# A change to a kernel

A Trainium2 kernel in Tile. Each change is traced through the code before it is run; then its result is given, and at the end why.

## The inputs

From the reference program:

~~~python
D_MODEL = 2048
BATCH = 1
SEQ = 512
DEPTH = 2
DEC_BATCH = 8
DEC_SEQ = 1
PAST_LEN = 2048
PAGE_SIZE = 128
ATT_WIDTH = D_MODEL // 2
RWKV_WIDTH = D_MODEL - ATT_WIDTH
HEAD_DIM = 64
N_Q_HEADS = ATT_WIDTH // HEAD_DIM
N_KV_HEADS = 4
GQA_GROUP = N_Q_HEADS // N_KV_HEADS
KV_WIDTH = N_KV_HEADS * HEAD_DIM
WINDOW = 128
BLOCK = WINDOW
ROT_DIM = HEAD_DIM // 4
ROPE_THETA = 500000.0
RW_HEAD = 64
RW_HEADS = RWKV_WIDTH // RW_HEAD
DECAY_LORA = 64
ICLR_LORA = 64
NORM_EPS = 1e-5
GN_EPS = 64e-5
NEG_BIG = -1e30
Q_OFF = 0
KA_OFF = Q_OFF + ATT_WIDTH
VA_OFF = KA_OFF + KV_WIDTH
R_OFF = VA_OFF + KV_WIDTH
KR_OFF = R_OFF + RWKV_WIDTH
VR_OFF = KR_OFF + RWKV_WIDTH
WD_OFF = VR_OFF + RWKV_WIDTH
AD_OFF = WD_OFF + DECAY_LORA
GA_OFF = AD_OFF + ICLR_LORA
GR_OFF = GA_OFF + ATT_WIDTH
IN_WIDTH = GR_OFF + RWKV_WIDTH
SHIFT_DIM = GA_OFF - R_OFF
kernel_name = "hymba_swa_sink_rwkv7_adaln_step"
_drawn_inputs = setup_inputs
def setup_inputs(seed: int = 0) -> dict:
    key = jax.random.key(seed)
    ks = jax.random.split(key, 25)
    f32 = jnp.float32
    def nrm(k, shape, s):
        return jax.random.normal(k, shape, f32) * s
    return {
        "x_prompt": nrm(ks[0], (BATCH, SEQ, D_MODEL), 1.0),
        "x_sample": nrm(ks[1], (DEC_BATCH, DEC_SEQ, D_MODEL), 1.0),
        "cache_k": nrm(ks[2], (DEPTH, DEC_BATCH, WINDOW, N_KV_HEADS, HEAD_DIM), 1.0),
        "cache_v": nrm(ks[3], (DEPTH, DEC_BATCH, WINDOW, N_KV_HEADS, HEAD_DIM), 1.0),
        "state_wkv": nrm(ks[4], (DEPTH, DEC_BATCH, RW_HEADS, RW_HEAD, RW_HEAD), 1.0),
        "state_shift": nrm(ks[5], (DEPTH, DEC_BATCH, SHIFT_DIM), 1.0),
        "c_prompt": nrm(ks[6], (BATCH, D_MODEL), 1.0),
        "c_sample": nrm(ks[7], (DEC_BATCH, D_MODEL), 1.0),
        "norm_g": 1.0 + nrm(ks[8], (DEPTH, D_MODEL), 0.01),
        "w_ada": nrm(ks[9], (DEPTH, D_MODEL, 3 * D_MODEL), 0.5 * D_MODEL ** -0.5),
        "b_ada": nrm(ks[10], (DEPTH, 3 * D_MODEL), 0.01),
        "w_in": nrm(ks[11], (DEPTH, D_MODEL, IN_WIDTH), D_MODEL ** -0.5),
        "mu_shift": jax.random.uniform(ks[12], (DEPTH, SHIFT_DIM), f32),
        "w0": nrm(ks[13], (DEPTH, RWKV_WIDTH), 0.5),
        "w_decay": nrm(ks[14], (DEPTH, DECAY_LORA, RWKV_WIDTH), 0.1),
        "a0": nrm(ks[15], (DEPTH, RWKV_WIDTH), 0.1),
        "w_iclr": nrm(ks[16], (DEPTH, ICLR_LORA, RWKV_WIDTH), 0.1),
        "k_k": 1.0 + nrm(ks[17], (DEPTH, RWKV_WIDTH), 0.1),
        "k_a": 1.0 + nrm(ks[18], (DEPTH, RWKV_WIDTH), 0.1),
        "r_k": nrm(ks[19], (DEPTH, RW_HEADS, RW_HEAD), 0.1),
        "ln_w": 1.0 + nrm(ks[20], (DEPTH, RWKV_WIDTH), 0.1),
        "ln_b": nrm(ks[21], (DEPTH, RWKV_WIDTH), 0.01),
        "sinks": nrm(ks[22], (DEPTH, N_Q_HEADS), 0.5),
        "w_out": nrm(ks[23], (DEPTH, D_MODEL, D_MODEL), D_MODEL ** -0.5),
        "final_g": 1.0 + nrm(ks[24], (D_MODEL,), 0.01),
    }
def setup_inputs(seed=0):
    import zlib
    import numpy as np
    out = dict(_drawn_inputs(seed))
    spreads = {}
    factors = {'norm_g': 4.019, 'ln_w': 2.931, 'ln_b': 21.444, 'sinks': 30.631, 'final_g': 31.186}
    for name, (base, spread) in spreads.items():
        noise = np.random.default_rng([zlib.crc32(name.encode()), seed]).standard_normal(out[name].shape)
        drawn = base * np.exp(spread * noise) if base else spread * noise
        out[name] = __import__('jax').numpy.asarray(drawn.astype(out[name].dtype))
    for name, factor in factors.items():
        out[name] = (out[name] * factor).astype(out[name].dtype)
    return out
~~~

## The kernel

This version passes the check below. Parts that the changes do not touch are left out, as marked.

~~~python
from contextlib import ExitStack
import numpy as np
import concourse.bass as bass
import concourse.tile as tile
from concourse import mybir
from concourse._compat import with_exitstack
F32 = mybir.dt.float32
F32R = mybir.dt.float32r
AF = mybir.ActivationFunctionType
ALU = mybir.AluOpType
AX = mybir.AxisListType
PSUM = bass.MemoryType.PSUM
DRAM = bass.MemoryType.DRAM
L = 2
D = 2048
KT = 16
T = 512
B = 8
N = T + B
NH = N // 2
SHT = 25
EPS = 1e-5
GN_EPS = 64e-5
NW2 = 68
RAWS = 4
DEC = float(np.exp(-0.5))
T_LORA = 0
T_R, T_KR, T_VR = 1, 2, 3
T_K = 25
T_V = 27
T_Q = 29
T_GR = 37
T_GA = 45
NT = 53
P_MU = 0
P_KK = 25
P_KA = 33
P_RK = 41
P_W0 = 49
P_A0 = 57
P_LNW = 65
P_LNB = 73
P_NG = 81
P_BADA = 97
P_SINK = 145
P_SINKS = 161
NP = 162
C_ID = 0
C_WM = 128
C_AM = 256
C_SEL = 512
C_ID64 = 640
C_ZM = 704
C_RST = 712
C_RC = C_RST + N
C_RS = C_RC + N
C_IDX = C_RS + N
NC = C_IDX + 256
C_BONES = NC
C_CMAT = NC + 128
C_ROT = NC + 256
KO = [8, 9, 10, 11, 12, 13, 14, 15, 0, 1, 2, 3, 4, 5, 6, 7]
EARLY = 3
RELOAD = 4
QA = 5
QS = [(P, m) for P in range(2) for m in range(4)]
def _order():
    o = [("L",)] + [("P", 0, i) for i in range(3)] + [("R", p) for p in range(4)]
    between = [("R", p) for p in range(4, 8)] + [("A", i) for i in range(EARLY)]
    for p in range(1, 8):
        o += [("P", p, i) for i in range(3)] + [between[p - 1]]
    o += [("K", 0), ("V", 0), ("K", 1), ("V", 1)]
    for i, q in enumerate(QS):
        o.append(("Q",) + q)
        if i == QA:
            o.append(("A", EARLY))
    o += [("A", i) for i in range(EARLY + 1, 8)]
    return o
ORDER = _order()
SIDE = 1
DIST = 8
SEQ = 14
ELT = 4
LOG = 30
INV = 95
DEPTH = 3
RMS = 24
NR = 4
GATEGAP = 48
ADAGAP = 40
ADQ = 3
FIRST = 6
LEAD = 14
LEADGAP = 7
W = [0, 0, 8, 8, 12, 12, 12, 24, 8, 12, 4, 16, 4, 4, 30, 4, 4, 4, 4, 4, 4, 4, 8, 8, 8, 6, 24, 24, 95, 8, 4, 4, 14, 14, 14, 12, 12, 16, 30, 8, 12, 12, 4, 20, 12, 30, 8, 30, 8, 12, 4, 8, 20, 8, 12, 12, 12, 4, 8, 30, 24, 8, 12, 12, 8, 8, 8, 4, 16, 8, 30, 4, 12, 7, 4, 8, 12, 6, 12, 6]
class Side:
    def __init__(self):
        self.active = []
        self.count = 0
        self.last = 0
    def add(self, gen):
        self.active.append([self.count, gen])
        return self.active[-1]
    def run(self, item):
        try:
            w = next(item[1])
        except StopIteration:
            self.active.remove(item)
            return
        item[0] = self.count + (w or DIST)
    def tick(self):
        self.count += 1
        if self.count - self.last < SIDE or not self.active:
            return
        item = min(self.active, key=lambda x: x[0])
        if item[0] <= self.count:
            self.last = self.count
            self.run(item)
    def drain(self, until=None):
        while self.active and not (until and until()):
            item = min(self.active, key=lambda x: x[0])
            self.count = max(self.count, item[0])
            self.run(item)
@with_exitstack
def body(ctx, tc, xt, ct, consts, pars, wada, win, wout, lora, sst, swkv, ck, cv, cvn, fing,
         o_y, o_kp, o_vp, o_sp, o_sh, o_ks, o_vs, o_vn, o_ss):
    nc = tc.nc
    ve, se, ge, pe, sy = nc.vector, nc.scalar, nc.gpsimd, nc.tensor, nc.sync
    cpool = ctx.enter_context(tc.tile_pool(name="const", bufs=1))
    wp = ctx.enter_context(tc.tile_pool(name="wp", bufs=4))
    lay = ctx.enter_context(tc.tile_pool(name="lay", bufs=1))
    wk = ctx.enter_context(tc.tile_pool(name="wk", bufs=1))
    sm = ctx.enter_context(tc.tile_pool(name="sm", bufs=4))
    accp = ctx.enter_context(tc.tile_pool(name="accp", bufs=2, space=PSUM))
    psp = ctx.enter_context(tc.tile_pool(name="psp", bufs=4, space=PSUM))
    dp = ctx.enter_context(tc.tile_pool(name="dp", bufs=2, space=DRAM))
    ctx.enter_context(tc.manual_schedule())
    side = Side()
    def t2(shape, name, dt=F32):
        return wk.tile(shape, dt, tag="t2", name=name, bufs=NW2)
    def ps1(name):
        return psp.tile([128, 512], F32, tag="ps", name=name)
    def v2(ap):
        return ap.rearrange("p (a b) -> p a b", a=2)
    cs = t2([128, KT * 32], "cs")
    sy.dma_start(out=cs.rearrange("p (k r) -> p k r", r=32), in_=ct)
    cst = cpool.tile([128, NC], F32, name="cst")
    par = cpool.tile([128, L, NP], F32, name="par")
    fg = cpool.tile([128, KT], F32, name="fg")
    mats = t2([128, 3, 128], "mats")
    sy.dma_start(out=cst[:, 0:128], in_=consts[:, 0:128])
    sy.dma_start(out=par, in_=pars.rearrange("l p c -> p l c"))
    x0 = []
    for k in range(KT):
        x = t2([128, N], "x")
        sy.dma_start(out=x, in_=xt[:, k])
        x0.append(x)
    xs0 = lay.tile([128, KT, B], F32, tag="xs", name="xs", bufs=1)
    one = cpool.tile([128, 1], F32, name="one")
    ve.memset(one, 1.0)
    ident = cst[:, C_ID:C_ID + 128]
    wmask = cst[:, C_WM:C_WM + 128]
    amask = cst[:, C_AM:C_AM + 256]
    selm = cst[:, C_SEL:C_SEL + 128]
    id64 = cst[:, C_ID64:C_ID64 + 64]
    zmask = cst[:, C_ZM:C_ZM + 8].rearrange("p (a m) -> p a m", a=2)
    rst = cst[:, C_RST:C_RST + N]
    rc = cst[:, C_RC:C_RC + N]
    rs = cst[:, C_RS:C_RS + N]
    idx = cst[:, C_IDX:C_IDX + 256].rearrange("p (j t) -> p j t", j=8)
    cT = cpool.tile([128, KT, 32], F32, name="cT")
    ch = t2([128, KT * 32], "ch")
    se.activation(out=ch, in_=cs, func=AF.Tanh, scale=0.5)
    ve.scalar_tensor_tensor(out=ch, in0=ch, scalar=1.0, in1=cs, op0=ALU.add, op1=ALU.mult)
    ve.tensor_scalar(out=cT, in0=ch.rearrange("p (k r) -> p k r", r=32), scalar1=0.5, scalar2=None,
                     op0=ALU.mult)
    hsel = cpool.tile([128, 2], F32, name="hsel")
    sel = cpool.tile([128, 3, 128], F32R, name="sel")
    bones, cmat, rotm = sel[:, 0], sel[:, 1], sel[:, 2]
    bia = cpool.tile([128, 1], F32, name="bia")
    ve.memset(bia, 64 * GN_EPS)
    mhalf = cpool.tile([128, 8], F32, name="mhalf")
    ve.memset(mhalf, -0.5)
    omu = cpool.tile([128, L, SHT], F32, name="omu")
    hwa = cpool.tile([128, L, 16], F32, name="hwa")
    hka = cpool.tile([128, L, 8], F32, name="hka")
    oka = cpool.tile([128, L, 8], F32, name="oka")
    lnw8 = cpool.tile([128, L, 8], F32, name="lnw8")
    nsk = cpool.tile([128, L, 17], F32, name="nsk")
    def derive():
        ve.tensor_copy(hsel, mats[:, 0, 0:128:64])
        ve.tensor_copy(sel, mats)
        ve.tensor_scalar(out=omu, in0=par[:, :, P_MU:P_MU + SHT], scalar1=-1.0, scalar2=1.0,
                         op0=ALU.mult, op1=ALU.add)
        ve.tensor_scalar(out=hwa, in0=par[:, :, P_W0:P_W0 + 16], scalar1=0.5, scalar2=None, op0=ALU.mult)
        ve.tensor_scalar(out=hka, in0=par[:, :, P_KA:P_KA + 8], scalar1=0.5, scalar2=None, op0=ALU.mult)
        ve.tensor_scalar(out=oka, in0=hka, scalar1=-1.0, scalar2=1.0, op0=ALU.mult, op1=ALU.add)
        ve.tensor_scalar(out=lnw8, in0=par[:, :, P_LNW:P_LNW + 8], scalar1=8.0, scalar2=None, op0=ALU.mult)
        ve.tensor_scalar(out=nsk, in0=par[:, :, P_SINK:P_SINK + 17], scalar1=-1.0, scalar2=None, op0=ALU.mult)
    mbd = [[cpool.tile([128, 128], F32, name=f"mbd{i}{j}") for j in range(2)] for i in range(2)]
    for i in range(2):
        for j in range(2):
            ge.memset(mbd[i][j], 0.0)
    mods = [lay.tile([128, 3, KT, 9], F32, tag="mod", name=f"mod{l}", bufs=2) for l in range(L)]
    x1 = dp.tile([128, KT, N], F32, tag="x1", name="x1", bufs=1)
    yd = dp.tile([L, 128, 8, N], F32, tag="yd", name="yd", bufs=1)
    gd = dp.tile([L, 128, KT, N], F32, tag="gd", name="gd", bufs=1)
    def ada(l, blocks, w, ahead, gap):
        mod = mods[l]
        jobs = [(n, k) for n in blocks for k in range(KT)]
        raws = {}
        def load(i):
            if i < len(jobs):
                n, k = jobs[i]
                raws[i] = [t2([128, 512], "rawa") for _ in range(w // 128)]
                for j, raw in enumerate(raws[i]):
                    c = 4 * w * n + 512 * j
                    sy.dma_start(out=raw, in_=wada[l, k * 128:(k + 1) * 128, c:c + 512])
        for i in range(ahead):
            load(i)
        yield gap
        for i, (n, k) in enumerate(jobs):
            if k == 0:
                ap = ps1("adps")
            raw = raws.pop(i)
            for g in range(4):
                pe.matmul(ap[32 * g:32 * g + 32, 0:w], cT[:, k, :],
                          raw[g] if w == 512 else raw[0][:, 128 * g:128 * g + 128],
                          start=(k == 0), stop=(k == KT - 1))
            load(i + ahead)
            if k < KT - 1:
                yield gap
                continue
            asb = t2([128, 512], "asb")
            se.copy(out=asb[:, 0:w], in_=ap[:, 0:w])
            yield W[2]
            q = n * w // 512
            tp = ps1("adT")
            for j in range(w // 128):
                pe.transpose(tp[:, 128 * j:128 * j + 128], asb[:, 128 * j:128 * j + 128], ident)
            for j in range(w // 128):
                ts = slice(j, 16, 4) if w == 512 else slice(4 * (n % 4), 4 * (n % 4) + 4)
                m = mod[:, q, ts]
                bada = par[:, l, P_BADA + 16 * q:P_BADA + 16 * q + 16]
                ve.tensor_tensor(
                    out=m, in0=tp[:, 128 * j:128 * j + 128].rearrange("p (g r) -> p g r", r=32)[:, :, 0:9],
                    in1=bada[:, ts].unsqueeze(2).to_broadcast([128, 4, 9]), op=ALU.add)
                if q == 1:
                    ve.tensor_scalar(out=m, in0=m, scalar1=1.0, scalar2=None, op0=ALU.add)
                    ve.tensor_tensor(out=m, in0=m, in1=par[:, l, P_NG:P_NG + 16][:, ts].unsqueeze(2)
                                     .to_broadcast([128, 4, 9]), op=ALU.mult)
            yield W[3]
    number = {"L": lambda: T_LORA, "P": lambda p, i: 1 + 3 * p + i, "K": lambda i: T_K + i, "V": lambda i: T_V + i,
              "Q": lambda P, m: T_Q + 4 * P + m, "R": lambda i: T_GR + i, "A": lambda i: T_GA + i}
    tiles = [number[it[0]](*it[1:]) for it in ORDER]
    wsrc = [src for l in range(L) for src in [win[l, t] for t in tiles] + [wout[l, t] for t in range(KT)]]
    wseq = []
    for b, n in ((0, FIRST), (NT + KT, 2)):
        wseq += [(b + i, q) for q in range(4) for i in range(n)]
        wseq += [(b + i, q) for i in range(n, NT + KT) for q in range(4)]
        wseq += [(b + i, q, 1) for i in range(NT + KT - 2, NT + KT) for q in range(4)]
    held = [(NT + KT + i, q) for q in range(2) for i in range(2)]
    raws, his, splits = {}, {}, {}
    def load_w(n):
        if n < len(wseq):
            i, q = wseq[n][:2]
            raws[n] = wp.tile([128, 4, 128], F32, tag="raw", name="raw", bufs=RAWS)
            sy.dma_start(out=raws[n], in_=wsrc[i][:, 4 * q:4 * q + 4, :])
    def head_w(n):
        if n < len(wseq):
            if wseq[n] in held:
                his[n] = t2([128, 512], "whi", F32R).rearrange("p (k c) -> p k c", k=4)
            else:
                his[n] = wp.tile([128, 4, 128], F32R, tag="hi", name="hi", bufs=DEPTH + 1)
            se.copy(out=his[n], in_=raws[n])
    def split_w(n):
        if n < len(wseq):
            hi = his.pop(n)
            head_w(n + 1)
            if wseq[n] in held:
                lo = t2([128, 512], "wlo", F32R).rearrange("p (k c) -> p k c", k=4)
            else:
                lo = wp.tile([128, 4, 128], F32R, tag="lo", name="lo", bufs=DEPTH)
            ve.tensor_tensor(out=lo, in0=raws.pop(n), in1=hi, op=ALU.subtract)
            splits[wseq[n]] = (n, hi, lo)
            load_w(n + RAWS)
    def acc_tile(name):
        return accp.tile([128, 2, 512], F32, tag="acc", name=name)
    def quarter(ps, key, hh, hl, k0=0, k1=KT, halves=(0, 1)):
        n, hi, lo = splits[key]
        for k in range(4 * key[1], 4 * key[1] + 4):
            for j, (a, b) in enumerate(((hi, hh[k]), (hi, hl[k]), (lo, hh[k]))):
                for h in halves:
                    stop = k == k1 - 1 and j == 2
                    pe.matmul(ps[:, h, 0:NH], a[:, k % 4], b[:, h * NH:(h + 1) * NH],
                              start=(k == k0 and j == 0), stop=stop)
                    if not stop:
                        side.tick()
        if key not in held or halves[-1]:
            del splits[key]
        if key not in held or not halves[0]:
            split_w(n + DEPTH)
    def gemm(i, hh, hl, name):
        ps = acc_tile(name)
        for q in range(4):
            quarter(ps, (i, q), hh, hl)
        return ps[:, :, 0:NH]
    def part(i, q, hh, hl, sums):
        ps = acc_tile("psS")
        quarter(ps, (i, q), hh, hl, 4 * q, 4 * q + 4)
        if q == 0:
            sums[i] = t2([128, N], "part")
            se.copy(out=v2(sums[i]), in_=ps[:, :, 0:NH])
        else:
            ve.tensor_tensor(out=v2(sums[i]), in0=v2(sums[i]), in1=ps[:, :, 0:NH], op=ALU.add)
    def high(x):
        a = t2([128, N], "xhi", F32R)
        se.copy(out=a, in_=x)
        return a
    def low(x, a):
        b = t2([128, N], "xlo", F32R)
        ve.tensor_tensor(out=b, in0=x, in1=a, op=ALU.subtract)
        return a, b
    def sums(lhsT, ab, h, name):
        p = ps1(name)
        for i in range(2):
            pe.matmul(p[:, 0:NH], lhsT, ab[i][:, h * NH:(h + 1) * NH], start=(i == 0), stop=(i == 1))
        return p[:, 0:NH]
    def sumsq(k, x, acc):
        sq = t2([128, N], "sq")
        se.activation(out=sq, in_=x, func=AF.Square)
        if k == 0:
            ve.tensor_copy(acc, sq)
        else:
            ve.tensor_tensor(out=acc, in0=acc, in1=sq, op=ALU.add)
    def rms(acc, h, rstd):
        c0 = h * NH
        ps = ps1("rms")
        for n in range(2):
            pe.matmul(ps[:, n:n + 1], acc[:, c0 + 128 * n:c0 + 128 * n + 128], one, start=True, stop=True)
        pe.matmul(ps[0:NR, 2:3], acc[:, c0 + 256:c0 + NH], one, start=True, stop=True)
        v = sm.tile([128, 4], F32, tag="rmsv", name="rmsv", bufs=2)
        ve.memset(v, 1.0)
        ve.tensor_scalar(out=v[:, 0:2], in0=ps[:, 0:2], scalar1=1.0 / D, scalar2=EPS, op0=ALU.mult, op1=ALU.add)
        ve.tensor_scalar(out=v[0:NR, 2:3], in0=ps[0:NR, 2:3], scalar1=1.0 / D, scalar2=EPS, op0=ALU.mult,
                         op1=ALU.add)
        r = sm.tile([128, 4], F32, tag="rmsr", name="rmsr", bufs=2)
        ge.tensor_tensor(out=r[:, 0:3], in0=v[:, 0:3], in1=mhalf[:, 0:3], op=ALU.pow)
        yield RMS
        pb = ps1("rmsb")
        for n in range(2):
            pe.matmul(pb[:, 128 * n:128 * n + 128], r[:, n:n + 1].to_broadcast([128, 128]), ident, start=True,
                      stop=True)
        pe.matmul(pb[:, 256:NH], r[0:NR, 2:3].to_broadcast([NR, 128]), ident[0:NR, 0:NR], start=True, stop=True)
        if h:
            se.copy(out=rstd[:, c0:c0 + NH], in_=pb[:, 0:NH])
        else:
            ve.tensor_copy(rstd[:, c0:c0 + NH], pb[:, 0:NH])
        yield 4
    def norm(l, rstd, xb, xs, ks, hh, hl, done, c0=0, c1=T):
        mod = mods[l]
        sl = slice(ks[0], ks[-1] + 1)
        if c1 == T:
            xk = xs[:, sl]
            ve.tensor_tensor(out=xk, in0=xk, in1=rstd[:, T:N].unsqueeze(1).to_broadcast([128, len(ks), B]),
                             op=ALU.mult)
            ve.tensor_tensor(out=xk, in0=xk, in1=mod[:, 1, sl, 1:9], op=ALU.mult)
            ve.tensor_tensor(out=xk, in0=xk, in1=mod[:, 0, sl, 1:9], op=ALU.add)
        xns = {}
        def scaled(k):
            xns[k] = t2([128, T], "xn")
            ve.scalar_tensor_tensor(out=xns[k][:, c0:c1], in0=xb[k][:, c0:c1], scalar=mod[:, 1, k, 0:1],
                                    in1=rstd[:, c0:c1], op0=ALU.mult, op1=ALU.mult)
        scaled(ks[0])
        for k in ks:
            xn = xns.pop(k)[:, c0:c1]
            if not c0:
                hh.append(t2([128, N], "hh", F32R))
                hl.append(t2([128, N], "hl", F32R))
            a, b = hh[k], hl[k]
            se.activation(out=a[:, c0:c1], in_=xn, func=AF.Identity, bias=mod[:, 0, k, 0:1])
            if c1 == T:
                se.copy(out=a[:, T:N], in_=xs[:, k])
            if k < ks[-1]:
                scaled(k + 1)
            ve.scalar_tensor_tensor(out=b[:, c0:c1], in0=xn, scalar=mod[:, 0, k, 0:1], in1=a[:, c0:c1],
                                    op0=ALU.add, op1=ALU.subtract)
            if c1 == T:
                ve.tensor_tensor(out=b[:, T:N], in0=xs[:, k], in1=a[:, T:N], op=ALU.subtract)
            done.append(k)
            yield W[75]
    def layer(l, hh, hl, xprev, xnext, start, after):
        mod = mods[l]
        base = l * (NT + KT)
        sstl = lay.tile([128, SHT, B], F32, tag="sst", name="sstl", bufs=1)
        sy.dma_start(out=sstl, in_=sst[l])
        stash = lay.tile([128, SHT, 9], F32, tag="stash", name="stash", bufs=1)
        dw = lay.tile([128, N], F32R, tag="dw", name="dw")
        da = lay.tile([128, N], F32R, tag="da", name="da")
        ysa = lay.tile([128, 8, B], F32, tag="ysa", name="ysa")
        gsa = lay.tile([128, 8, B], F32, tag="gsa", name="gsa")
        yb = {}
        yo = {}
        def shifted(ps, j, m):
            prev = t2([128, 528], "prev")
            ve.memset(prev[:, 0:1], 0.0)
            se.copy(out=v2(prev[:, 1:N + 1]), in_=ps)
            ve.tensor_copy(stash[:, j, :], ps[:, 1, NH - 9:NH])
            se.activation(out=v2(m), in_=ps, func=AF.Identity, scale=omu[:, l, j:j + 1])
            yield W[4]
            ve.tensor_copy(prev[:, T:N], sstl[:, j, :])
            ve.scalar_tensor_tensor(out=m, in0=prev[:, 0:N], scalar=par[:, l, P_MU + j:P_MU + j + 1], in1=m,
                                    op0=ALU.mult, op1=ALU.add)
        def lora_in(ps):
            dm = t2([128, N], "dm")
            yield from shifted(ps, 24, dm)
            yield W[5]
            se.activation(out=dm[0:64], in_=dm[0:64], func=AF.Tanh)
            se.copy(out=dw[0:64], in_=dm[0:64])
            se.copy(out=da[64:128], in_=dm[64:128])
            yield W[6]
            ve.tensor_tensor(out=dw[64:128], in0=dm[0:64], in1=dw[0:64], op=ALU.subtract)
            ve.tensor_tensor(out=da[0:64], in0=dm[64:128], in1=da[64:128], op=ALU.subtract)
        def chain(p, lw, r, kr, v):
            pc = lambda c: par[:, l, c + p:c + p + 1]
            yield W[7]
            smp = sm.tile([128, 6, B], F32, tag="smp", name="smp", bufs=3)
            rbd = sm.tile([128, B, 2], F32, tag="rbd", name="rbd", bufs=2)
# ... lines 429 to 465 left out
            pend8 = sm.tile([128, 8], F32, tag="pend", name="pend", bufs=3)
# ... lines 467 to 483 left out
            for i, x in enumerate((r, kk, ka, k, v)):
                ge.tensor_copy(smp[:, i], x[:, T:N])
            yield W[17]
            c64 = lambda ap: ap[:, 0:T].rearrange("p (c t) -> p c t", t=64)
            qk = []
            kb = []
            for g in range(2):
# ... lines 491 to 503 left out
                yield W[21]
            bc = lambda ap: ap.unsqueeze(2).to_broadcast([128, B, 64])
            rkh = high(rk)
            at = [[], []]
            d1 = dp.tile([2, 16, 32, 32], F32, tag="d1", name="d1")
            for g in range(2):
                for h in range(2):
# ... lines 511 to 520 left out
                    for b in range(2):
                        sy.dma_start(out=d1[b, 8 * h + 4 * g:8 * h + 4 * g + 4].rearrange("c s t -> s c t"),
                                     in_=a[64 + 32 * b:96 + 32 * b, :, 64 + 32 * b:96 + 32 * b])
            rks = low(rk, rkh)
            yield W[23]
            b2 = rk
            for h in range(2):
                sl = slice(h * NH, (h + 1) * NH)
                ve.tensor_tensor(out=b2[:, sl], in0=sums(bones, rks, h, "bp"), in1=v[:, sl], op=ALU.mult)
                yield W[24]
            f = wk.tile([128, 32, 32], F32, tag="inv", name="f", bufs=1)
            for j in range(4):
                sy.dma_start(out=f[j:128:4], in_=d1.rearrange("b c s t -> (b c) s t"))
            xi = wk.tile([128, 8, 32], F32, tag="xi", name="xi", bufs=1)
            ge.tensor_copy(xi, idx)
            tmp = wk.tile([128, 8, 31], F32, tag="invt", name="tmp", bufs=1)
            kbt = []
            sv = []
            for s in range(31):
                tv = tmp[:, :, 0:31 - s]
                ge.tensor_tensor(out=tv, in0=f[:, s:s + 1, s + 1:32].to_broadcast([128, 8, 31 - s]),
                                 in1=xi[:, :, s:s + 1].to_broadcast([128, 8, 31 - s]), op=ALU.mult)
                ge.tensor_tensor(out=xi[:, :, s + 1:32], in0=xi[:, :, s + 1:32], in1=tv, op=ALU.add)
                if s in (10, 20):
                    g = s // 10 - 1
# ... lines 546 to 551 left out
                if s == 5:
                    ps = ps1("vsT")
                    pe.transpose(ps[0:B, 0:128], smp[:, 4], ident)
                    vrow = sm.tile([B, 128], F32, tag="vrow", name="vrow", bufs=2)
                    se.copy(out=vrow, in_=ps[0:B, 0:128])
                    d3 = dp.tile([B, 128], F32, tag="d3", name="d3")
                    sy.dma_start(out=d3, in_=vrow)
                if s in (15, 25):
                    g = (s - 5) // 10 - 1
                    ps = ps1("vT").rearrange("p (x t) -> p x t", t=128)
                    for e in range(4):
                        c = 4 * g + e
                        pe.transpose(ps[0:64, e, :], v[:, 64 * c:64 * c + 64], ident)
                    b = t2([128, 4, 128], "sv")
                    se.copy(out=b[0:64], in_=ps[0:64])
                    sv.append(b)
                yield W[25] if s < 20 else W[74]
            yield W[26]
            d2 = dp.tile([2, 16, 32, 32], F32, tag="d2", name="d2")
            sy.dma_start(out=d2.rearrange("b c (j i) t -> (b c j) i t", j=4), in_=xi)
            yield W[27]
            xT = []
            for h in range(2):
                a = t2([128, 8, 64], "xT")
                ge.memset(a[96:128, :, 0:32], 0.0)
                for b in range(2):
                    sy.dma_start(out=a[64 + 32 * b:96 + 32 * b, :, 32 * b:32 * b + 32],
                                 in_=d2[b, 8 * h:8 * h + 8].rearrange("c j t -> j c t"))
                xT.append(a)
            yield W[28]
            x1s, pas = [], []
            for h in range(2):
                x1s.append(sm.tile([128, 8, 32], F32, tag="x1", name="x1", bufs=2))
                ve.transpose(out=x1s[h][64:96], in_=xT[h][64:96, :, 0:32])
            yield W[29]
            for h in range(2):
# ... lines 588 to 600 left out
            for c in range(8):
# ... lines 602 to 618 left out
                rr = sm.tile([128, 128], F32, tag="rr", name="rr", bufs=2)
                ve.tensor_copy(rr[64:128], rp)
                yield W[32]
                if c:
                    mp = sm.tile([128, 128], F32, tag="mp", name="mp", bufs=2)
# ... lines 624 to 637 left out
                for h in range(2):
                    hs = slice(64 * h, 64 * h + 64)
                    if c:
                        ve.scalar_tensor_tensor(out=m1[hs, hs], in0=mn[hs], scalar=pend8[hs, c:c + 1],
                                                in1=mp[hs, hs], op0=ALU.mult, op1=ALU.add)
                    else:
                        ve.tensor_scalar(out=m1[hs, hs], in0=mn[hs], scalar1=pend8[hs, c:c + 1],
                                         scalar2=None, op0=ALU.mult)
# ... lines 646 to 723 left out
        def keys(P, ps):
# ... lines 725 to 727 left out
            kS[P] = lay.tile([128, B], F32, tag=f"ks{P}", name="ks")
# ... lines 729 to 740 left out
        def values(P, ps):
            vt = t2([128, N], "vTT")
            se.copy(out=v2(vt), in_=ps)
            sy.dma_start(out=o_vp[l, :, P], in_=vt[:, T - 128:T])
            sy.dma_start(out=o_vn[l, :, P], in_=vt[:, T:N])
            vs = lay.tile([128, B], F32, tag=f"vs{P}", name="vs")
            ve.tensor_copy(vs, vt[:, T:N])
            vT[P] = vs
            yield W[51]
            ps = ps1("vtk").rearrange("p (n c) -> p n c", n=4)
            for n in range(4):
                pe.transpose(ps[:, n, :], vt[:, 128 * n:128 * n + 128], ident)
            vk = t2([128, 4, 128], "vtok")
            se.copy(out=vk, in_=ps)
            vtok[P] = vk
        def attend(P, m, ps):
# ... lines 757 to 779 left out
            for n0 in range(0, 4, 2):
                s = []
                mx = sm.tile([128, 2, 4], F32, tag="mx", name="mx", bufs=4)
                es = sm.tile([128, 2, 4], F32, tag="es", name="es", bufs=4)
# ... lines 784 to 853 left out
        def attend_samples():
            sy.dma_start(out=o_vs[l], in_=cvn[l, :, 1:128, :])
            pn = sm.tile([128, B], F32, tag="pn", name="pn", bufs=1)
            osb = sm.tile([128, 2, B, 4], F32, tag="osb", name="osb", bufs=1)
            osp = sm.tile([128, 2, B, 4], F32, tag="osp", name="osp", bufs=1)
            kc, vc = {}, {}
            def load(b):
                if b < B:
                    kc[b] = t2([128, 2, 132], "ktc")
                    sy.dma_start(out=kc[b][:, :, 0:128], in_=ck[l, :, :, b, :])
                    vc[b] = t2([128, 256], "vc")
                    sy.dma_start(out=vc[b], in_=cv[l, :, b, :])
            load(0)
            yield W[60]
            for b in range(B):
# ... lines 869 to 880 left out
                st4 = sm.tile([128, 4], F32, tag="st4", name="st4", bufs=4)
# ... lines 882 to 906 left out
            z = sm.tile([128, 2, B, 4], F32, tag="z", name="z", bufs=1)
# ... lines 908 to 913 left out
            for P in range(2):
                ve.tensor_tensor(out=osb[:, P], in0=bv[:, P], in1=vT[P].unsqueeze(2).to_broadcast([128, B, 4]),
                                 op=ALU.mult)
                ve.tensor_tensor(out=ysa[:, 4 * P:4 * P + 4].rearrange("p m b -> p b m"), in0=osb[:, P],
                                 in1=osp[:, P], op=ALU.add)
            yield from gate_samples()
        def split_samples(k):
            a, b = yo[k]
            ve.tensor_tensor(out=ysa[:, k], in0=ysa[:, k], in1=gsa[:, k], op=ALU.mult)
            se.copy(out=a[:, T:N], in_=ysa[:, k])
            ve.tensor_tensor(out=b[:, T:N], in0=ysa[:, k], in1=a[:, T:N], op=ALU.subtract)
        def split_y(k, y):
            a = t2([128, N], "yh", F32R)
            b = t2([128, N], "yl", F32R)
            w = N if k >= 8 else T
            se.copy(out=a[:, 0:w], in_=y[:, 0:w])
            yield W[66]
            ve.tensor_tensor(out=b[:, 0:w], in0=y[:, 0:w], in1=a[:, 0:w], op=ALU.subtract)
            yo[k] = (a, b)
            if k < 8 and done_s:
                split_samples(k)
        def gate_samples():
            done_s.append(1)
            for k in [k for k in range(8) if k in yo]:
                split_samples(k)
                yield W[67]
        def gate(k, ps):
            th = t2([128, N], "th")
            se.activation(out=v2(th), in_=ps, func=AF.Tanh, scale=0.5)
            yield W[68]
            ve.scalar_tensor_tensor(out=v2(th), in0=v2(th), scalar=1.0, in1=ps, op0=ALU.add, op1=ALU.mult)
            if k < 8:
                ve.tensor_scalar(out=gsa[:, k], in0=th[:, T:N], scalar1=0.5, scalar2=None, op0=ALU.mult)
            if k in yb:
                yield from gated(k, th)
            else:
                sy.dma_start(out=gd[l, :, k], in_=th)
        def gated(k, th):
            ve.scalar_tensor_tensor(out=th[:, 0:T], in0=yb.pop(k), scalar=0.5, in1=th[:, 0:T], op0=ALU.mult,
                                    op1=ALU.mult)
            yield W[69]
            yield from split_y(k, th)
        def reload():
            for k in range(8, KT):
                y = t2([128, N], "yre")
                sy.dma_start(out=y, in_=yd[l, :, k - 8])
                yield W[70]
                yield from split_y(k, y)
                yield W[71]
        def now(gen):
            side.run(side.add(gen))
        pr = {}
        for t, it in enumerate(ORDER):
            kind, i = it[0], it[1:]
            ps = start(t) if t < (2 if l else FIRST) else gemm(base + t, hh, hl, "ps" + kind)
            if kind == "L":
                now(lora_in(ps))
            elif kind == "P":
                pr[i] = t2([128, N], ("r", "kr", "v")[i[1]])
                now(shifted(ps, 8 * i[1] + i[0], pr[i]))
                if i[1] == 0:
                    lw = sm.tile([128, 2, 128], F32, tag="lw", name="lw", bufs=1)
                    sy.dma_start(out=lw, in_=lora[l, :, :, 128 * i[0]:128 * i[0] + 128])
                if i[1] == 2:
                    side.add(chain(i[0], lw, *(pr.pop((i[0], j)) for j in range(3))))
            elif kind == "K":
                side.add(keys(i[0], ps))
            elif kind == "V":
                side.add(values(i[0], ps))
            elif kind == "Q":
                if i == QS[ADQ]:
                    side.add(ada(l, [2], 512, 1, GATEGAP))
                side.add(attend(*i, ps))
            elif kind == "R":
                now(gate(8 + i[0], ps))
            elif kind == "A":
                if i[0] >= EARLY:
                    side.drain(lambda: i[0] in yb)
                if i[0] == RELOAD:
                    side.drain(lambda: len(done_q) == 8 and len(done_r) == 8)
                    side.add(reload())
                now(gate(i[0], ps))
        sy.dma_start(out=o_sh[l], in_=stash)
        side.drain(lambda: done_s and len(yo) == KT)
        def modulation():
            yield from ada(l + 1, range(2), 512, 1, ADAGAP)
            modulated.append(l + 1)
        if l + 1 < L:
            side.add(modulation())
        acc = lay.tile([128, N], F32, tag="ssq", name="acc", bufs=1)
        xs = lay.tile([128, KT, B], F32, tag="xs", name="xsn", bufs=1)
        yh, yl = [yo[k][0] for k in KO], [yo[k][1] for k in KO]
        xb, xo = [], {}
        added = [0, 0]
        def begin(m):
            xo[m] = t2([128, N], "xo")
            sy.dma_start(out=xo[m], in_=xprev[:, m])
            xb.append(t2([128, N], "xnew"))
        def residual(m, ps, h):
            xn = xb[m]
            c0, c1 = h * NH, NH + h * (T - NH)
            ve.scalar_tensor_tensor(out=xn[:, c0:c1], in0=ps[:, h, 0:c1 - c0], scalar=mod[:, 2, m, 0:1],
                                    in1=xo[m][:, c0:c1], op0=ALU.mult, op1=ALU.add)
            if h:
                ve.tensor_tensor(out=xs[:, m], in0=ps[:, 1, T - NH:NH], in1=mod[:, 2, m, 1:9], op=ALU.mult)
                ve.tensor_tensor(out=xs[:, m], in0=xs[:, m], in1=xo[m][:, T:N], op=ALU.add)
        def finish(m, halves):
            xn = xb[m]
            if halves[-1]:
                ve.tensor_copy(xn[:, T:N], xs[:, m])
                if xnext is not None:
                    sy.dma_start(out=xnext[:, m], in_=xn)
            cols = slice(halves[0] * NH, (halves[-1] + 1) * NH)
            sq = t2([128, N], "sq")
            se.activation(out=sq[:, cols], in_=xn[:, cols], func=AF.Square)
            yield W[72] if m < KT - 1 else 2
            if m:
                ve.tensor_tensor(out=acc[:, cols], in0=acc[:, cols], in1=sq[:, cols], op=ALU.add)
            else:
                ve.tensor_copy(acc, sq)
            for h in halves:
                added[h] += 1
        def then(h):
            while added[h] < KT:
                yield 1
            yield from after(h, acc, xb, xs)
        for m in range(KT - 2):
            begin(m)
            ps = gemm(base + NT + m, yh, yl, "psO")
            for h in range(2):
                residual(m, ps, h)
            now(finish(m, (0, 1)))
        pss = {}
        for h in range(2):
            for m in range(KT - 2, KT):
                if not h:
                    begin(m)
                    pss[m] = acc_tile("psO")
                for q in range(4):
                    quarter(pss[m], (base + NT + m, q) + (1,) * h, yh, yl, halves=(h,))
                residual(m, pss[m], h)
                now(finish(m, (h,)))
            side.add(then(h))
    first = ada(0, [n for q in range(4) for n in (q, 4 + q)], 128, 12, 0)
    next(first)
    acc = lay.tile([128, N], F32, tag="ssq", name="acc0", bufs=1)
    hh, hl, sums0 = [], [], {}
    def channels(q):
        for _ in range(2 * (KT + 1)):
            next(first)
            yield W[73]
        yield from norm(0, rstd, x0, xs0, range(4 * q, 4 * q + 4), hh, hl, [])
    lead = channels(0)
    for k in range(KT):
        sumsq(k, x0[k], acc)
    for _ in range(KT + 1):
        next(lead)
    rstd = t2([128, N], "rstd")
    roots = [rms(acc, h, rstd) for h in range(2)]
    for g in roots + roots:
        next(g)
    sy.dma_start(out=xs0, in_=xt[:, :, T:N])
    for n in range(RAWS):
        load_w(n)
    sy.dma_start(out=mats, in_=consts[:, NC:NC + 384].rearrange("p (i c) -> p i c", i=3))
    sy.dma_start(out=cst[:, 128:NC], in_=consts[:, 128:NC])
    sy.dma_start(out=fg, in_=fing)
    for _ in lead:
        pass
    derive()
    head_w(0)
    for n in range(DEPTH):
        split_w(n)
    for q in range(3):
        follow = channels(q + 1)
        for _ in range(LEAD):
            next(follow)
        side.add(follow)
        for i in range(FIRST):
            part(i, q, hh, hl, sums0)
        side.drain()
    def start0(t):
        part(t, 3, hh, hl, sums0)
        return v2(sums0.pop(t))
    def after0(h, acc, xb, xs):
        if not h:
            rstd1.append(t2([128, N], "rstd"))
        yield from rms(acc, h, rstd1[0])
        while not modulated:
            yield 1
        yield from norm(1, rstd1[0], xb, xs, range(8), hh1, hl1, done[h], h * NH, NH + h * (T - NH))
        if h:
            yield from norm(1, rstd1[0], xb, xs, range(8, KT), hh1, hl1, done[2])
    hh1, hl1, rstd1, modulated, done = [], [], [], [], [[], [], []]
    layer(0, hh, hl, xt, x1, start0, after0)
    started = [acc_tile("psS"), acc_tile("psS")]
    for h, q in [(0, 0), (0, 1), (1, 0), (1, 1), (2, 2), (2, 3)]:
        side.drain(lambda: len(done[h]) >= 4 * (q % 2) + 4)
        for i in range(2):
            quarter(started[i], (NT + KT + i, q), hh1, hl1, halves=(0, 1) if h == 2 else (h,))
    def after1(h, acc, xb, xs):
        if not h:
            out.append(t2([128, N], "rstd"))
        yield from rms(acc, h, out[0])
        c0, c1 = h * NH, h * NH + NH
        for k in range(KT):
            if not h:
                out.append(t2([128, N], "yo"))
            o = out[1 + k]
            if h and k % 3 == 2:
                ge.tensor_scalar(out=o[:, c0:c1], in0=xb[k][:, c0:c1], scalar1=fg[:, k:k + 1], scalar2=None,
                                 op0=ALU.mult)
                ge.tensor_tensor(out=o[:, c0:c1], in0=o[:, c0:c1], in1=out[0][:, c0:c1], op=ALU.mult)
            else:
                ve.scalar_tensor_tensor(out=o[:, c0:c1], in0=xb[k][:, c0:c1], scalar=fg[:, k:k + 1],
                                        in1=out[0][:, c0:c1], op0=ALU.mult, op1=ALU.mult)
            sy.dma_start(out=o_y[:, k, c0:c1], in_=o[:, c0:c1])
            yield 4
    out = []
    layer(1, hh1, hl1, x1, None, lambda t: started[t][:, :, 0:NH], after1)
    side.drain()
def _q_heads():
    return [[8 * P + 4 * u + m for u in range(2)] for P in range(2) for m in range(4)]
def _columns():
    r = np.arange
    cols = [r(4608, 4736)]
    for p in range(8):
        cols += [o + 128 * p + r(128) for o in (1536, 2560, 3584)]
    cols += [1024 + r(128), 1152 + r(128), 1280 + r(128), 1408 + r(128)]
    heads = [np.concatenate([64 * h + r(64) for h in hs]) for hs in _q_heads()]
    cols += heads
    cols += [5760 + 128 * p + r(128) for p in range(8)]
    cols += [4736 + h for h in heads]
    rows = heads + [1024 + 128 * p + r(128) for p in range(8)]
    return np.concatenate(cols), np.concatenate([rows[k] for k in KO])
def _constants():
    f = np.float32
    c = np.zeros((128, NC + 384), f)
    p = np.arange(128)
    c[:, C_ID:C_ID + 128] = np.eye(128)
    blk = (p[:, None] // 64 == p[None] // 64).astype(f)
    c[:, C_BONES:C_BONES + 128] = blk
    c[:, C_CMAT:C_CMAT + 128] = np.eye(128) - blk / 64
# ... lines 1157 to 1161 left out
    c[:, C_ROT:C_ROT + 128] = rot
    s, t = np.arange(64)[:, None], np.arange(64)[None]
    c[0:64, C_WM:C_WM + 64] = s <= t
    c[64:128, C_WM:C_WM + 64] = s <= t
    c[0:64, C_WM + 64:C_WM + 128] = s < t
    c[64:128, C_WM + 64:C_WM + 128] = s < t
    kj = np.arange(256)[None]
    rel = 128 + p[:, None] - kj
    c[:, C_AM:C_AM + 256] = np.where((rel >= 0) & (rel <= 128), 0.0, -1e30)
    c[:, C_SEL:C_SEL + 128] = (p[:, None] // 32) % 2 == p[None] // 64
    c[:, C_ID64:C_ID64 + 64] = p[:, None] % 64 == np.arange(64)[None]
    zm = np.zeros((128, 2, 4), f)
    for kv in range(4):
# ... lines 1175 to 1192 left out
    c[:, C_IDX:NC] = np.tile(np.eye(32).reshape(4, 256), (32, 1))
# ... lines 1194 to 1229 left out
_OUTS = [
# ... lines 1231 to 1240 left out
def _results(r):
    tr = lambda x, *ax: np.ascontiguousarray(np.transpose(x, ax))
    y = tr(r["y"], 2, 1, 0).reshape(N, D)
    cache = lambda x: tr(x.reshape(L, 2, 64, 2, 128), 0, 4, 3, 1, 2).reshape(L, 1, 128, 4, 64)
    sp = tr(r["sp"].reshape(L, 8, 2, 64, 64), 0, 1, 2, 4, 3).reshape(L, 1, 16, 64, 64)
    sh = tr(r["sh"], 0, 3, 2, 1).reshape(L, 9, SHT * 128)
    ks = tr(r["ks"].reshape(L, 2, 64, 2, B, 128), 0, 4, 5, 3, 1, 2).reshape(L, B, 128, 4, 64)
    vn = tr(r["vn"].reshape(L, 2, 64, 2, B), 0, 4, 3, 1, 2).reshape(L, B, 1, 256)
    vs = np.concatenate([r["vs"], vn], axis=2).reshape(L, B, 128, 4, 64)
    ss = tr(r["ss"].reshape(L, 8, 2, 64, B, 64), 0, 4, 1, 2, 5, 3).reshape(L, B, 16, 64, 64)
    return (y[None, 0:T], y[T:, None], cache(r["kp"]), cache(r["vp"]), sp, sh[:, 0:1], ks, vs, ss, sh[:, 1:9])
def kernel(**inputs):
# ... lines 1253 to 1258 left out
    for name, a in _arrays(inputs).items():
        arrays[f"in_{name}_dram"] = a
        args.append(nc.dram_tensor(f"in_{name}_dram", a.shape, _mybir.dt.from_np(a.dtype), kind="ExternalInput").ap())
    for name, shape in _OUTS:
        args.append(nc.dram_tensor(f"out_{name}_dram", shape, F32, kind="ExternalOutput").ap())
# ... lines 1264 to 1268 left out
~~~

## The check

Each version is built for the chip and then run in the instruction-level simulator with its race detector on. The run must end, and the outputs must be finite and agree with the reference within bounds. A version can fail by a data race, a semaphore race, a deadlock, NaN or inf, wrong values, a read of memory that it has not written, or a refusal by the build. The simulator fills memory that was never written with NaN and refuses most reads of bytes that still belong to an earlier tile. Tile gives a tile its slot at its first write; tiles of one tag take their slots in the order in which the code first writes them, while other ready work may be reordered; a deadlock over slots is found when the kernel is built.

## Change 1, to the kernel above

~~~diff
--- before.py
+++ after.py
@@ -85,12 +85,16 @@
 INV = 95
 DEPTH = 3
 RMS = 24
+HQ = 3
+AHEAD = 16
+PN = (2,)
+ADDED = 20
 NR = 4
-GATEGAP = 48
+GATEGAP = 11
 ADAGAP = 40
 ADQ = 3
-FIRST = 6
-LEAD = 14
+FIRST = 7
+LEAD = 4
 LEADGAP = 7
 W = [0, 0, 8, 8, 12, 12, 12, 24, 8, 12, 4, 16, 4, 4, 30, 4, 4, 4, 4, 4, 4, 4, 8, 8, 8, 6, 24, 24, 95, 8, 4, 4, 14, 14, 14, 12, 12, 16, 30, 8, 12, 12, 4, 20, 12, 30, 8, 30, 8, 12, 4, 8, 20, 8, 12, 12, 12, 4, 8, 30, 24, 8, 12, 12, 8, 8, 8, 4, 16, 8, 30, 4, 12, 7, 4, 8, 12, 6, 12, 6]
 class Side:
@@ -147,7 +151,6 @@
     cst = cpool.tile([128, NC], F32, name="cst")
     par = cpool.tile([128, L, NP], F32, name="par")
     fg = cpool.tile([128, KT], F32, name="fg")
-    mats = t2([128, 3, 128], "mats")
     sy.dma_start(out=cst[:, 0:128], in_=consts[:, 0:128])
     sy.dma_start(out=par, in_=pars.rearrange("l p c -> p l c"))
     x0 = []
@@ -187,7 +190,7 @@
     oka = cpool.tile([128, L, 8], F32, name="oka")
     lnw8 = cpool.tile([128, L, 8], F32, name="lnw8")
     nsk = cpool.tile([128, L, 17], F32, name="nsk")
-    def derive():
+    def derive(mats):
         ve.tensor_copy(hsel, mats[:, 0, 0:128:64])
         ve.tensor_copy(sel, mats)
         ve.tensor_scalar(out=omu, in0=par[:, :, P_MU:P_MU + SHT], scalar1=-1.0, scalar2=1.0,
@@ -259,7 +262,7 @@
         wseq += [(b + i, q) for q in range(4) for i in range(n)]
         wseq += [(b + i, q) for i in range(n, NT + KT) for q in range(4)]
         wseq += [(b + i, q, 1) for i in range(NT + KT - 2, NT + KT) for q in range(4)]
-    held = [(NT + KT + i, q) for q in range(2) for i in range(2)]
+    held = [(NT + KT + i, q) for q in range(HQ) for i in range(2)]
     raws, his, splits = {}, {}, {}
     def load_w(n):
         if n < len(wseq):
@@ -369,8 +372,12 @@
         xns = {}
         def scaled(k):
             xns[k] = t2([128, T], "xn")
-            ve.scalar_tensor_tensor(out=xns[k][:, c0:c1], in0=xb[k][:, c0:c1], scalar=mod[:, 1, k, 0:1],
-                                    in1=rstd[:, c0:c1], op0=ALU.mult, op1=ALU.mult)
+            o, x, m = xns[k][:, c0:c1], xb[k][:, c0:c1], mod[:, 1, k, 0:1]
+            if k % 4 in PN:
+                ge.tensor_tensor(out=o, in0=x, in1=rstd[:, c0:c1], op=ALU.mult)
+                ge.tensor_scalar(out=o, in0=o, scalar1=m, scalar2=None, op0=ALU.mult)
+            else:
+                ve.scalar_tensor_tensor(out=o, in0=x, scalar=m, in1=rstd[:, c0:c1], op0=ALU.mult, op1=ALU.mult)
         scaled(ks[0])
         for k in ks:
             xn = xns.pop(k)[:, c0:c1]
@@ -530,7 +537,7 @@
                 yield W[24]
             f = wk.tile([128, 32, 32], F32, tag="inv", name="f", bufs=1)
             for j in range(4):
-                sy.dma_start(out=f[j:128:4], in_=d1.rearrange("b c s t -> (b c) s t"))
+                ge.dma_start(out=f[j:128:4], in_=d1.rearrange("b c s t -> (b c) s t"))
             xi = wk.tile([128, 8, 32], F32, tag="xi", name="xi", bufs=1)
             ge.tensor_copy(xi, idx)
             tmp = wk.tile([128, 8, 31], F32, tag="invt", name="tmp", bufs=1)
@@ -568,14 +575,14 @@
                 yield W[25] if s < 20 else W[74]
             yield W[26]
             d2 = dp.tile([2, 16, 32, 32], F32, tag="d2", name="d2")
-            sy.dma_start(out=d2.rearrange("b c (j i) t -> (b c j) i t", j=4), in_=xi)
+            ge.dma_start(out=d2.rearrange("b c (j i) t -> (b c j) i t", j=4), in_=xi)
             yield W[27]
             xT = []
             for h in range(2):
                 a = t2([128, 8, 64], "xT")
                 ge.memset(a[96:128, :, 0:32], 0.0)
                 for b in range(2):
-                    sy.dma_start(out=a[64 + 32 * b:96 + 32 * b, :, 32 * b:32 * b + 32],
+                    ge.dma_start(out=a[64 + 32 * b:96 + 32 * b, :, 32 * b:32 * b + 32],
                                  in_=d2[b, 8 * h:8 * h + 8].rearrange("c j t -> j c t"))
                 xT.append(a)
             yield W[28]
@@ -982,7 +989,7 @@
                 side.add(values(i[0], ps))
             elif kind == "Q":
                 if i == QS[ADQ]:
-                    side.add(ada(l, [2], 512, 1, GATEGAP))
+                    side.add(ada(l, range(8, 12), 128, 2, GATEGAP))
                 side.add(attend(*i, ps))
             elif kind == "R":
                 now(gate(8 + i[0], ps))
@@ -1036,6 +1043,7 @@
         def then(h):
             while added[h] < KT:
                 yield 1
+            yield ADDED
             yield from after(h, acc, xb, xs)
         for m in range(KT - 2):
             begin(m)
@@ -1054,16 +1062,19 @@
                 residual(m, pss[m], h)
                 now(finish(m, (h,)))
             side.add(then(h))
-    first = ada(0, [n for q in range(4) for n in (q, 4 + q)], 128, 12, 0)
+    first = ada(0, [n for q in range(4) for n in (q, 4 + q)], 128, AHEAD, 0)
     next(first)
     acc = lay.tile([128, N], F32, tag="ssq", name="acc0", bufs=1)
     hh, hl, sums0 = [], [], {}
     def channels(q):
         for _ in range(2 * (KT + 1)):
             next(first)
-            yield W[73]
+            yield LEADGAP
         yield from norm(0, rstd, x0, xs0, range(4 * q, 4 * q + 4), hh, hl, [])
-    lead = channels(0)
+    def stream():
+        for q in range(4):
+            yield from channels(q)
+    lead = stream()
     for k in range(KT):
         sumsq(k, x0[k], acc)
     for _ in range(KT + 1):
@@ -1075,23 +1086,25 @@
     sy.dma_start(out=xs0, in_=xt[:, :, T:N])
     for n in range(RAWS):
         load_w(n)
-    sy.dma_start(out=mats, in_=consts[:, NC:NC + 384].rearrange("p (i c) -> p i c", i=3))
-    sy.dma_start(out=cst[:, 128:NC], in_=consts[:, 128:NC])
-    sy.dma_start(out=fg, in_=fing)
-    for _ in lead:
-        pass
-    derive()
+    while len(hh) < 4:
+        next(lead)
     head_w(0)
     for n in range(DEPTH):
         split_w(n)
+    for _ in range(LEAD):
+        next(lead)
+    side.add(lead)
     for q in range(3):
-        follow = channels(q + 1)
-        for _ in range(LEAD):
-            next(follow)
-        side.add(follow)
         for i in range(FIRST):
+            if (q, i) == (2, 1):
+                mats = t2([128, 3, 128], "mats")
+                sy.dma_start(out=mats, in_=consts[:, NC:NC + 384].rearrange("p (i c) -> p i c", i=3))
+                sy.dma_start(out=cst[:, 128:NC], in_=consts[:, 128:NC])
+                sy.dma_start(out=fg, in_=fing)
+            if (q, i) == (2, FIRST - 1):
+                derive(mats)
             part(i, q, hh, hl, sums0)
-        side.drain()
+        side.drain(lambda: len(hh) >= 4 * q + 8)
     def start0(t):
         part(t, 3, hh, hl, sums0)
         return v2(sums0.pop(t))
@@ -1101,14 +1114,14 @@
         yield from rms(acc, h, rstd1[0])
         while not modulated:
             yield 1
-        yield from norm(1, rstd1[0], xb, xs, range(8), hh1, hl1, done[h], h * NH, NH + h * (T - NH))
+        yield from norm(1, rstd1[0], xb, xs, range(4 * HQ), hh1, hl1, done[h], h * NH, NH + h * (T - NH))
         if h:
-            yield from norm(1, rstd1[0], xb, xs, range(8, KT), hh1, hl1, done[2])
+            yield from norm(1, rstd1[0], xb, xs, range(4 * HQ, KT), hh1, hl1, done[2])
     hh1, hl1, rstd1, modulated, done = [], [], [], [], [[], [], []]
     layer(0, hh, hl, xt, x1, start0, after0)
     started = [acc_tile("psS"), acc_tile("psS")]
-    for h, q in [(0, 0), (0, 1), (1, 0), (1, 1), (2, 2), (2, 3)]:
-        side.drain(lambda: len(done[h]) >= 4 * (q % 2) + 4)
+    for h, q in [(h, q) for h in range(2) for q in range(HQ)] + [(2, q) for q in range(HQ, 4)]:
+        side.drain(lambda: len(done[h]) >= 4 * (q - HQ * (h == 2)) + 4)
         for i in range(2):
             quarter(started[i], (NT + KT + i, q), hh1, hl1, halves=(0, 1) if h == 2 else (h,))
     def after1(h, acc, xb, xs):
~~~

### Trace

1. Hunks, in order.
- Constants: HQ=3, AHEAD=16, PN=(2,), ADDED=20, GATEGAP 11, FIRST 7, LEAD 4.
- `mats` (tag t2) is allocated later and passed to `derive`.
- `held` grows from 4 to 6 keys (t2 `whi`/`wlo`).
- `scaled`: k=2,6,10,14 run on GpSimd.
- `chain`: DMAs d1→`f`, `xi`→d2, d2→`xT` move to the GpSimd queue.
- Gate `ada`: blocks 8..11, w=128, ahead 2; writes `mod[:, 2]`, uses tag ps.
- `then`: one more yield.
- Prologue: one `stream` generator; loads of `mats`, `cst[:, 128:NC]`, `fg` and `derive` move into q=2; `drain` gets a condition.
- `after0` and `started`: norm splits at k=12.

2. Prologue: is `hh[k]` written before `part` reads it? `first` yields once, then 15+2=17 times per block; 8 blocks give 136 = 4×34 calls of `next(first)`. In `norm`, `hh.append` and all writes of `a`, `b` lie in one resume before `yield W[75]`, so `len(hh) >= 4` means k=3 is fully traced. Drains stop at 8, 12, 16, which are the inputs of quarters 1, 2, 3. Only 17 steps of `lead` run before `rstd` and the `xs0` load; `norm` starts after step 34. `lead` keeps one trailing step, which ends in StopIteration. No quarter outruns its inputs.

3. Moved constants. Before (2,1), `ada` and `rms` read `ident` = `cst[:, 0:128]`, `one`, `mhalf`, `par`, `cT`, all written earlier; `norm` reads no constant. `mats` is loaded at (2,1) and read at (2,6). `omu`, `sel`, `nsk`, the masks and `idx` are first read inside `layer`, after the q loop; `fg` in `after1`. Each has its writer first.

4. FIRST=7. `wseq` lists (i,q) with i<7 per q, the order `part` consumes. `start` covers t=0..6: L, P0×3, R0..R2; `gate` then takes an SBUF `ps`, a legal second input for VectorE and ScalarE. A part gives 24−2=22 ticks, a gemm 94. Does the shorter t=6 squeeze chain 0 against chain 1 on the bufs=1 tiles `f`, `xi`, `lw`? The gap is 3×22+94+282=442 ticks, against 376 between later chains; `lw` for p=1 loads 254 ticks after chain 0 starts, against 188 later. Chain 0 has more room than its successors.

5. Gate `ada` indices. n=8: c=4096, q=8·128//512=2, ts=0:4; n=11: c=5632..6144, q=2, ts=12:16. Group g takes columns 512n+128g, tile 4(n%4)+g; the old form gave 512g+128j, tile 4g+j = `slice(j, 16, 4)`. Both are natural order. Each g writes its own quadrant, with `start` at k=0. The Trainium skill, PSUM — Partial Sum Buffer, states that groups in different quadrants of one bank are independent.

6. No drain waits for the gate `ada`. Is `mod[:, 2, m]` traced before `residual`? Block 8 ends about 11+15·11+16=192 ticks after Q3; block 11 about 735. Q4, Q5, A3, Q6, Q7, A4..A7 and the first psO give 940 ticks before m=0, and 940+12·94=2068 before m=12. Queueing behind other generators would have to nearly triple the time. It holds one ps tile at a time (`adps` until the copy, then `adT`) and 2 to 3 `rawa` tiles instead of 4 to 8. The attention code is left out, so its ps peak is not counted; this generator does not add to it.

7. HQ=3 weights. At the end of layer 0, (69,0), (70,0), (69,1) are split. The six h=0 quarters keep their keys and split (70,1), (69,2), (70,2), (69,3), (70,3), (71,0). Non-held `lo`: three, bufs=3. Non-held `hi`: those plus the head of (71,1), four, bufs=4. The h=1 quarters delete and split nothing. Quarter (69,3) finishes its matmuls before `split_w` asks for the next `lo`. Exactly full, never over.

8. `started` loop. Thresholds: `done[0]` and `done[1]` at 4, 8, 12, with `range(12)` giving 12; `done[2]` at 4·0+4=4, with `range(12, 16)` giving 4. Bank h starts at k=0, j=0 and stops at k=15, j=2 in the two-half quarter; the halves are separate banks. Half 0 writes columns 0:260, half 1 writes 260:512 and 512:520, and `xs[:, 0:12]` and `xs[:, 12:16]` are each scaled once. Can half 1 index `hh1[k]` before half 0 appends it? `modulation` takes 40+2·616=1272 ticks against 1316+94 available before `then(0)`, so neither waits long on `modulated`; `then(1)` comes 94 ticks later with the same delays and the same cadence of 8. Half 0 stays ahead.

9. t2 slots, 68. Prologue at the start of channel 3: x0 4, hh/hl 24, rawa 16, part 7, rstd, mats, asb: 54. Layer boundary: y 32, xnew 16, xo 2, rstd 1, sq 1 = 52 during m=14 half 1; `norm` now begins about 20+24+4 ticks in, when m=15 starts freeing 8 y tiles per 12 ticks while norm adds 2 per 8 ticks and seven held tiles arrive. Afterwards: xnew 16, hh1/hl1 24, held 12, rstd 1, xn 4 = 57. Below the limit at each point. Tile sizes and bufs are unchanged, so SBUF does not grow.

10. GpSimd in `scaled`. `o`, `x`, `rstd` and the pointer scalar `mod[:, 1, k, 0:1]` are all F32 SBUF; `rstd` is the copy out of PSUM, not PSUM. The value is x·rstd·m, the same product in another order. The second instruction reads in place the partitions the first wrote, each core its own, and Tile tracks that dependency and the later ScalarE and VectorE reads. GpSimd neighbours there are the `pow` in `rms`, each traced before the `norm` that uses its result.

11. DMAs on GpSimd. All are plain F32 copies between SBUF and DRAM, no transpose or PSUM. The Trainium skill, DMA: Bandwidth & Descriptors, ties only transposes to the hardware queues and warns that queue order does not order dependent DMAs and that an SBUF partition comes from dim 0 only. `f[j:128:4]` steps partitions in dim 0; the four j are disjoint. Runs: 32 of 4 KiB for `f`, 128 of 1 KiB for d2, 256 of 128 B per `xT` load, small for the descriptor ring. d1 is written on sync and read on GpSimd; d2 is written and read on GpSimd; both are pool tiles, so completion waits come from Tile. The memset of `a[96:128, :, 0:32]` is disjoint from both loads. Each wait on the GpSimd queue is for work traced earlier, so no cycle forms. Whether the software queue treats a partition step of 4 differently, the Trainium skill does not say.

12. Weighing. No step reached a fault. The riskiest new access is the half-1 `norm` reading `hh1[k]` and the three held quarters; it is closed by `side.drain(lambda: len(done[h]) >= 4 * (q - HQ * (h == 2)) + 4)`. Residual risks are a slot deadlock in the retimed left-out code and a refusal of the strided `f` load. The forecast is a pass.

Verdict before the run: it passes the check (chance of passing: 82 in 100).

### Result

The version passed the check.

## Why change 1 passed

A near version was refused by the build:

~~~text
ValueError: I-485: Engine Pool is invalid for TensorScalarPtr instruction. Must be DVE. A scalar_tensor_tensor runs only on the Vector engine (DVE), and the compiler refuses the program. Use nc.vector.scalar_tensor_tensor
  line 1085, in body: for _ in lead:
  line 1069, in channels: yield from norm(0, rstd, x0, xs0, range(4 * q, 4 * q + 4), hh, hl, [])
  line 388, in norm: scaled(k + 1)
  line 375, in scaled: (ge if k % 4 in PN else ve).scalar_tensor_tensor(out=xns[k][:, c0:c1], in0=xb[k][:, c0:c1], scalar=mod[:, 1, k, 0:1],
~~~

From that version to this one (the hunks that bear on the fault; 9 others are left out):

~~~diff
--- before.py
+++ after.py
@@ -87,12 +87,13 @@
 RMS = 24
 HQ = 3
-PN = (1, 3)
+AHEAD = 16
+PN = (2,)
 ADDED = 20
 NR = 4
-GATEGAP = 48
+GATEGAP = 11
 ADAGAP = 40
 ADQ = 3
-FIRST = 6
-LEAD = 14
+FIRST = 7
+LEAD = 4
 LEADGAP = 7
 W = [0, 0, 8, 8, 12, 12, 12, 24, 8, 12, 4, 16, 4, 4, 30, 4, 4, 4, 4, 4, 4, 4, 8, 8, 8, 6, 24, 24, 95, 8, 4, 4, 14, 14, 14, 12, 12, 16, 30, 8, 12, 12, 4, 20, 12, 30, 8, 30, 8, 12, 4, 8, 20, 8, 12, 12, 12, 4, 8, 30, 24, 8, 12, 12, 8, 8, 8, 4, 16, 8, 30, 4, 12, 7, 4, 8, 12, 6, 12, 6]
@@ -373,6 +373,10 @@
         def scaled(k):
             xns[k] = t2([128, T], "xn")
-            (ge if k % 4 in PN else ve).scalar_tensor_tensor(out=xns[k][:, c0:c1], in0=xb[k][:, c0:c1], scalar=mod[:, 1, k, 0:1],
-                                    in1=rstd[:, c0:c1], op0=ALU.mult, op1=ALU.mult)
+            o, x, m = xns[k][:, c0:c1], xb[k][:, c0:c1], mod[:, 1, k, 0:1]
+            if k % 4 in PN:
+                ge.tensor_tensor(out=o, in0=x, in1=rstd[:, c0:c1], op=ALU.mult)
+                ge.tensor_scalar(out=o, in0=o, scalar1=m, scalar2=None, op0=ALU.mult)
+            else:
+                ve.scalar_tensor_tensor(out=o, in0=x, scalar=m, in1=rstd[:, c0:c1], op0=ALU.mult, op1=ALU.mult)
         scaled(ks[0])
         for k in ks:
~~~

The most fragile place is the GpSimd branch of `scaled`. The near version sent the fused form there: `(ge if k % 4 in PN else ve).scalar_tensor_tensor(...)`. With `PN = (1, 3)`, `scaled(0)` went to VectorE, and the first `scaled(k + 1)`, k=1, went to GpSimd. The build refused it as I-485: "Engine Pool is invalid for TensorScalarPtr instruction. Must be DVE."

The deciding rule comes from that message: a `scalar_tensor_tensor` runs only on the Vector engine. The refusal gives no program, so nothing reached a chip.

The passing version keeps `ve.scalar_tensor_tensor` under `else:` and gives GpSimd two separate instructions, `ge.tensor_tensor(out=o, in0=x, in1=rstd[:, c0:c1], op=ALU.mult)` and `ge.tensor_scalar(out=o, in0=o, scalar1=m, scalar2=None, op0=ALU.mult)`. The result is x·rstd·m, the same product in another order. `PN = (2,)` only selects k=2, 6, 10, 14; it would not have avoided the refusal. The build accepted the pointer scalar `m` on `ge.tensor_scalar`, the form already printed in `after1`.

All operands are SBUF tiles starting at partition 0, with `rstd` copied out of PSUM in `rms`, so the rule that GpSimd has no PSUM access (the Trainium skill, PSUM — Partial Sum Buffer) is met. On a chip: not run.

The trace in hindsight. The forecast was right. Step 10 came closest, but tested memory, value and ordering, not whether the opcode is legal on GpSimd; step 12 ranked `hh1[k]` riskiest instead.

Step 2, "one trailing step, which ends in StopIteration": this holds; after the `yield W[75]` of k=15, one resume ends `norm`, `channels(3)` and `stream`. Step 4, "A part gives 24−2=22 ticks, a gemm 94", holds.

Step 9, "seven held tiles arrive", holds: during half 1 of m=15 come `hi` and `lo` of (69,0), (70,0) and (69,1) and `hi` of (70,1). Five more follow in the h=0 quarters of the `started` loop, which makes the 12.

Step 12 is wrong in part: the quoted `side.drain` guards the `started` quarters, but it does not order the half-1 `norm` after the half-0 `norm` that appends `hh1[k]`. Only the head start counted in step 8 does that.

Steps 4 and 6 estimated ticks across left-out `chain` and `attend` lines. The result settles, for build and simulator only, the slot deadlock and the `f[j:128:4]` load.

To carry over. When elementwise work moves from VectorE to GpSimd, check each opcode against the engine as well as each operand's memory: the build accepts `scalar_tensor_tensor` only on the Vector engine, while a `tensor_tensor` followed by a `tensor_scalar` on SBUF operands was accepted on GpSimd here.
